# A change to a kernel

A Trainium2 kernel in Tile. Each change is traced through the code before it is run; then its result is given, and at the end why.

## The inputs

From the reference program:

~~~python
D_MODEL = 2048
BATCH = 1
SEQ = 256
DEPTH = 2
N_EVEN = (DEPTH + 1) // 2
N_ODD = DEPTH // 2
N_MEM = 256
ROPE_THETA = 500000.0
ROT_FRAC = 4
EPS = 1e-6
Q_BLOCK = 128
MLA_HEADS = 8
MLA_Q_RANK = 512
MLA_KV_RANK = 256
MLA_NOPE = 128
MLA_ROPE = 64
MLA_V = 128
MOBA_HEADS = 8
MOBA_DH = 128
MOBA_BLOCK = 256
MOBA_TOPK = 3
MOBA_QCHUNK = 32
SWA_HEADS = 16
SWA_KV_HEADS = 2
SWA_DH = 64
SWA_WINDOW = 128
DIL_HEADS = 6
DIL_DH = 128
DIL_PATTERNS = ((128, 1), (512, 4), (2048, 16))
MEM_HEADS = 4
MEM_DH = 128
MEMQ_W = MEM_HEADS * MEM_DH
EVEN_VW = MLA_HEADS * MLA_V + MOBA_HEADS * MOBA_DH + MEMQ_W
EVEN_SPLITS = (MLA_Q_RANK, MLA_KV_RANK, MLA_ROPE, 3 * MOBA_HEADS * MOBA_DH, MEMQ_W, EVEN_VW)
EVEN_IN = sum(EVEN_SPLITS)
ODD_VW = SWA_HEADS * SWA_DH + DIL_HEADS * DIL_DH + MEMQ_W
ODD_SPLITS = ((SWA_HEADS + 2 * SWA_KV_HEADS) * SWA_DH, 3 * DIL_HEADS * DIL_DH, MEMQ_W, ODD_VW)
ODD_IN = sum(ODD_SPLITS)
kernel_name = "hybrid_mla_moba_swa_dilated_memory"
def setup_inputs(seed: int = 0) -> dict:
    key = jax.random.key(seed)
    ks = jax.random.split(key, 20)
    def dense(k, shape):
        return jax.random.normal(k, shape, jnp.float32) * shape[-2] ** -0.5
    def gain(k, shape):
        return 1.0 + 0.02 * jax.random.normal(k, shape, jnp.float32)
    return {
        "x": jax.random.normal(ks[0], (BATCH, SEQ, D_MODEL), jnp.float32),
        "mem": jax.random.normal(ks[1], (BATCH, N_MEM, D_MODEL), jnp.float32),
        "ev_norm_g": gain(ks[2], (N_EVEN, D_MODEL)),
        "ev_w_in": dense(ks[3], (N_EVEN, D_MODEL, EVEN_IN)),
        "ev_q_norm_g": gain(ks[4], (N_EVEN, MLA_Q_RANK)),
        "ev_w_uq": dense(ks[5], (N_EVEN, MLA_Q_RANK, MLA_HEADS * (MLA_NOPE + MLA_ROPE))),
        "ev_kv_norm_g": gain(ks[6], (N_EVEN, MLA_KV_RANK)),
        "ev_w_ukv": dense(ks[7], (N_EVEN, MLA_KV_RANK, MLA_HEADS * (MLA_NOPE + MLA_V))),
        "ev_mem_norm_g": gain(ks[8], (N_EVEN, D_MODEL)),
        "ev_w_mem_kv": dense(ks[9], (N_EVEN, D_MODEL, 2 * MEMQ_W)),
        "ev_w_out": dense(ks[10], (N_EVEN, EVEN_VW, D_MODEL)),
        "od_norm_g": gain(ks[11], (N_ODD, D_MODEL)),
        "od_w_in": dense(ks[12], (N_ODD, D_MODEL, ODD_IN)),
        "od_sinks": 0.5 * jax.random.normal(ks[13], (N_ODD, SWA_HEADS), jnp.float32),
        "od_mem_norm_g": gain(ks[14], (N_ODD, D_MODEL)),
        "od_w_mem_kv": dense(ks[15], (N_ODD, D_MODEL, 2 * MEMQ_W)),
        "od_w_out": dense(ks[16], (N_ODD, ODD_VW, D_MODEL)),
        "final_norm_g": gain(ks[17], (D_MODEL,)),
    }
def setup_inputs(seed=0):
    import zlib
    import numpy as np
    out = dict(_drawn_inputs(seed))
    spreads = {}
    factors = {'ev_norm_g': 8.0,
     'ev_q_norm_g': 8.0,
     'ev_kv_norm_g': 8.0,
     'ev_mem_norm_g': 8.0,
     'od_norm_g': 8.0,
     'od_sinks': 180.256,
     'od_mem_norm_g': 8.0,
     'final_norm_g': 22.65}
    for name, (base, spread) in spreads.items():
        noise = np.random.default_rng([zlib.crc32(name.encode()), seed]).standard_normal(out[name].shape)
        drawn = base * np.exp(spread * noise) if base else spread * noise
        out[name] = __import__('jax').numpy.asarray(drawn.astype(out[name].dtype))
    for name, factor in factors.items():
        out[name] = (out[name] * factor).astype(out[name].dtype)
    return out
~~~

## The kernel

This version passes the check below. Parts that the changes do not touch are left out, as marked.

~~~python
from collections import deque
from contextlib import ExitStack
import numpy as np
import concourse.bass as bass
import concourse.tile as tile
from concourse import mybir
from concourse._compat import with_exitstack
F32 = mybir.dt.float32
F32R = mybir.dt.float32r
AF = mybir.ActivationFunctionType
OP = mybir.AluOpType
PSUM = bass.MemoryType.PSUM
DRAM = bass.MemoryType.DRAM
S = 256
D = 2048
EPS = 1e-6
NEG = -1e30
HB = 4
RB = 4
AHEAD = HB - 1
NQK = 11
NBIG = 4
NSPL = 4
XIN, XSQ, MSQ = 9, 16, 24
LEAD = 32
WCOLS, BCOL = 1088, 24
def _cols(start, n=128):
    return np.arange(start, start + n)
class Grp:
    def __init__(self, kind, parts, order=None):
        self.kind, self.parts = kind, parts
        if kind == "b":
            if order is None:
                (_, cols, kt, _), = parts
                order = [(0, m, k) for m in range(len(cols)) for k in range(kt)]
            self.order = order
            assert len(order) % 8 == 0
            self.sizes = [1024] * (len(order) // 8)
        else:
            self.mat, self.cols, self.kt, self.rows = parts[0]
            self.nc = len(self.cols)
            self.sizes = [2 * self.nc] * (self.kt // 2)
    def pack(self, mats):
        if self.kind == "a":
            w = mats[self.mat] if self.rows is None else mats[self.mat][self.rows]
            w = w[:, self.cols].reshape(self.kt // 2, 2, 128, self.nc)
            return w.transpose(0, 2, 1, 3).reshape(-1)
        out = np.empty((len(self.order), 128, 128), np.float32)
        for i, (mat, cols, kt, rows) in enumerate(self.parts):
            w = mats[mat] if rows is None else mats[mat][rows]
            w = w[:, np.concatenate(cols)].reshape(kt, 128, len(cols), 128)
            at = [j for j, t in enumerate(self.order) if t[0] == i]
            out[at] = w[[self.order[j][2] for j in at], :, [self.order[j][1] for j in at], :]
        return out.reshape(-1, 8, 128, 128).transpose(0, 2, 1, 3).reshape(-1)
# ... lines 55 to 57 left out
def _gate0(kt):
    return _cols(4416 + kt * 128)
def _rows1():
    r = []
    for k in KORD1:
        if k < 8:
            r.append(np.concatenate([_cols(k * 64, 64), _cols((k + 8) * 64, 64)]))
        else:
            r.append(_cols(k * 128))
    return np.concatenate(r)
def _gate1(kt):
    if kt < 8:
        return 4096 + np.concatenate([_cols(kt * 64, 64), _cols((kt + 8) * 64, 64)])
    return 4096 + _cols(kt * 128)
def _plan():
    p = []
    def add(name, kind, mat, cols, kt, rows=None, order=None):
        p.append((name, Grp(kind, [(mat, cols, kt, rows)], order)))
# ... lines 76 to 135 left out
NLAY = 1280
G_EV, G_EVM, G_OD, G_ODM, G_Q, G_KV = 0, 16, 32, 48, 64, 68
def _consts():
    f = np.float32
    def tab(rot):
        inv = (f(1.0) / (f(500000.0) ** (np.arange(0, rot, 2, dtype=f) / f(rot)))).astype(f)
        ang = (np.arange(S, dtype=f)[:, None] * inv[None, :]).astype(f)
        return np.cos(ang).T.astype(f), np.sin(ang).T.astype(f)
# ... lines 144 to 159 left out
    dist = qi - ki
    def blocks(m):
        return np.concatenate([m[0:128, 0:128], m[128:256, 0:256]], axis=1)
    l0[:, 512:896] = blocks(np.where(dist >= 0, f(0), f(NEG)))
    l1 = c[:, C_LAY + NLAY:]
    c16, s16 = tab(16)
    l1[:, 0:256] = 1.0
    for p in range(128):
        r = p % 64
        if r < 16:
            l1[p, 0:256] = c16[r % 8]
            l1[p, 256:512] = -s16[r % 8] if r < 8 else s16[r % 8]
    l1[:, 512:896] = blocks(np.where((dist >= 0) & (dist <= 127), f(0), f(NEG)))
    cnt = ((dist >= 0) & (dist <= 128)).astype(f) + ((dist >= 0) & (dist % 4 == 0)) \
        + ((dist >= 0) & (dist % 16 == 0))
    ln = np.log(np.maximum(cnt, 1.0).astype(np.float64)) * np.sqrt(128.0)
    l1[:, 896:1280] = blocks(np.where(cnt > 0, ln, NEG).astype(f))
    return c
@with_exitstack
def body(ctx, tc, xr, xT, memT, memr, wall, gains, fing, sinks, consts, out):
    nc = tc.nc
    plan = _plan()
    pers = ctx.enter_context(tc.tile_pool(name="pers", bufs=1))
    wp = ctx.enter_context(tc.tile_pool(name="wp", bufs=1))
    work = ctx.enter_context(tc.tile_pool(name="work", bufs=1))
    small = ctx.enter_context(tc.tile_pool(name="small", bufs=1))
    ps = ctx.enter_context(tc.tile_pool(name="ps", bufs=1, space=PSUM))
    dram = ctx.enter_context(tc.tile_pool(name="dram", bufs=1, space=DRAM))
    ctx.enter_context(tc.manual_schedule())
    class Free:
        def __init__(self, name, n, shape, pool=None, dt=F32):
            self.name = name
            self.free = deque((pool or pers).tile(shape, dt, name=f"{name}{i}") for i in range(n))
            self.low = n
        def get(self):
            assert self.free, f"no {self.name} left"
            t = self.free.popleft()
            self.low = min(self.low, len(self.free))
            return t
        def put(self, t):
            self.free.append(t)
    pers.tile([128, LEAD], F32, name="lead")
    bufA = pers.tile([128, 18, 512], F32R, name="bufA")
    bufB = pers.tile([128, 20, 512], F32R, name="bufB")
    cst = small.tile([128, C_LAY], F32, name="cst")
    lay = small.tile([128, NLAY], F32, name="lay")
    gn = small.tile([128, 70], F32, name="gn")
    snk = small.tile([128, 2, 16], F32, name="snk")
    ones = small.tile([128, 128], F32, name="ones")
    warm = small.tile([128, 2], F32, name="warm")
    mhalf = small.tile([128, 2], F32, name="mhalf")
    Rm = small.tile([128, 256], F32, name="Rm")
    rm = small.tile([128, 2], F32, name="rm")
    kpe = [None, bufA[:, 16, :], bufA[:, 17, :]]
    kc = [None, bufB[:, 16, :]]
    vz = small.tile([128, 2, 128], F32, name="vz")
    vzr = bufB[:, 19, :].rearrange("p (a s c) -> p a s c", a=2, s=2)
    qk = Free("qk", NQK, [128, 256])
    big = Free("big", NBIG, [128, 1024])
    vr = Free("vr", 2, [128, 1024], dt=F32R)
    spl = Free("spl", NSPL, [128, 512], dt=F32R)
    osg = qk
    banks = Free("at", 4, [128, 512], ps)
    ident = cst[:, C_ID:C_ID + 128]
    x1d = dram.tile([4, 128, 1024], F32, name="x1d")
    def wtile(tag, n=256, bufs=2):
        return (small if n < 256 else work).tile([128, n], F32, name=tag, tag=tag, bufs=bufs)
    sizes, offs, kinds = [], [], []
    first = {}
    o = 0
    for name, g in plan:
        first[name] = len(sizes)
        for s in g.sizes:
            sizes.append(s)
            kinds.append(g.kind)
            offs.append(o)
            o += 128 * s
    npieces = len(sizes)
    inserts = {}
    for j in range(4):
# ... lines 240 to 254 left out
    for i in range(npieces):
        stream += inserts.get(i, [])
        if i not in early:
            stream.append(("w", i))
    X, XB = {}, {}
    st8 = {"dma": 0, "use": 0, "inflight": 0}
    raws, splits = {}, {}
    def issue(it):
        if it[0] in "we":
            i = it[1]
            n = sizes[i]
            t = wp.tile([128, 1024], F32, name="raw", tag="raw", bufs=RB)
            src = bass.AP(tensor=wall.tensor, offset=wall.offset + offs[i], ap=[[n, 128], [1, n]])
            nc.sync.dma_start(t[:, :n], src)
            raws[it] = t
        elif it[0] in "mq":
            t = wp.tile([128, 1024], F32, name="raw", tag="raw", bufs=RB)
# ... lines 272 to 274 left out
        elif it[0] == "g":
            for h in range(4):
                t = qk.get()
                GF.append(t)
                nc.sync.dma_start(t, bass.AP(tensor=fing.tensor, offset=fing.offset + 256 * (4 * it[1] + h),
                                             ap=[[0, 128], [1, 256]]))
        elif it[0] == "c":
            nc.sync.dma_start(cst, consts[:, 0:C_LAY])
            nc.sync.dma_start(lay, consts[:, C_LAY:C_LAY + NLAY])
            nc.sync.dma_start(snk[:, 0, :], bass.AP(tensor=sinks.tensor, offset=sinks.offset, ap=[[0, 128], [1, 16]]))
        else:
            t = big.get()
            nc.sync.dma_start(t, (None, xr, x1d)[it[1]][it[2]])
            X[it[1], it[2]] = t.rearrange("p (t c) -> p t c", t=2)
            XB[it[1], it[2]] = t
    def dma_ahead():
        while st8["dma"] < len(stream):
            if st8["dma"] == 1:
                nc.sync.dma_start(gn, gains)
            it = stream[st8["dma"]]
            if it[0] in "wemq":
                if st8["inflight"] == RB:
                    return
                st8["inflight"] += 1
            issue(it)
            st8["dma"] += 1
    later = []
    def consume(it, late=False):
        if it[0] in "we":
# ... lines 304 to 309 left out
            else:
                c = BCOL if kinds[i] == "b" else 0
                hi, lo = (wp.tile([128, WCOLS], F32R, name=h, tag=h, bufs=HB)[:, c:c + 1024] for h in ("hi", "lo"))
            nc.scalar.activation(hi[:, :n], raw[:, :n], AF.Copy)
            splits[i] = (hi, lo)
            def sub():
                nc.vector.tensor_tensor(lo[:, :n], raw[:, :n], hi[:, :n].bitcast(F32), op=OP.subtract)
                st8["inflight"] -= 1
                dma_ahead()
# ... lines 319 to 322 left out
        elif it[0] == "m":
# ... lines 324 to 326 left out
            for k in range(4):
                kt = 4 * j + k
                m = raw[:, 256 * k:256 * (k + 1)]
                g = gn[:, gc + kt:gc + kt + 1]
                nc.scalar.activation(dst[:, kt, 0:256], m, AF.Copy, scale=g)
                nc.vector.scalar_tensor_tensor(dst[:, kt, 256:512], m, g, dst[:, kt, 0:256].bitcast(F32),
                                               op0=OP.mult, op1=OP.subtract)
# ... lines 334 to 341 left out
    GF, nsq = [], [0, 0]
    def ensure(n, late=False):
        n = min(n, npieces)
        while n not in splits and st8["use"] < len(stream) and (n < npieces):
            it = stream[st8["use"]]
            consume(it, late and it == ("w", n))
            st8["use"] += 1
            dma_ahead()
    def sumsq(acc, src, first):
        if first:
            nc.scalar.activation(acc, src, AF.Square)
        else:
            n = src.shape[-1]
            t = wtile("sq", 512, 1)
            nc.scalar.activation(t[:, 0:n], src, AF.Square)
            nc.vector.tensor_tensor(acc, acc, t[:, 0:n], op=OP.add)
    active, queue = [], deque()
    ctl = {"i": 0, "gap": 0, "pace": 5, "max": 4, "heads": 0}
    def launch(g):
        active.append(g)
    def head(g):
        ctl["heads"] += 1
        yield from g
        ctl["heads"] -= 1
    def run_bg():
        ctl["gap"] += 1
        if queue and ctl["heads"] < ctl["max"] and ctl["gap"] >= ctl["pace"]:
            active.append(head(queue.popleft()))
            ctl["gap"] = 0
        for g in list(active):
            try:
                next(g)
            except StopIteration:
                active.remove(g)
    mmring = deque()
    def mmtile():
        if len(mmring) == 4:
            mmring.popleft()["force"]()
        mmring.append({})
        return ps.tile([128, 512], F32, name="mm", tag="mm", bufs=4), mmring[-1]
    def g_evac(slots, evac):
        it = evac()
        left = [1]
        def force():
            if left:
                left.clear()
                for _ in it:
                    pass
        for r in slots:
            r["force"] = force
        yield
        while left:
            try:
                next(it)
# ... lines 396 to 399 left out
    def step(halves):
        i = ctl["i"]
        ensure(i)
        done = []
        halves(*splits[i], 0, done)
        while later:
            later.pop(0)()
        for g in done:
# ... lines 408 to 411 left out
        del splits[i]
        ensure(i + AHEAD, True)
        for g in done:
            launch(g)
        run_bg()
        ctl["i"] = i + 1
    pos = {"g": 0}
    def run(name, xv, evac):
# ... lines 420 to 423 left out
        if g.kind == "b":
# ... lines 425 to 427 left out
            def piece(chunk):
                def mm(hi, lo, half, done):
                    for s, (u, m, kt) in list(enumerate(chunk))[4 * half:4 * half + 4]:
# ... lines 431 to 435 left out
                        c = slice(128 * s, 128 * s + 128)
                        nc.tensor.matmul(p, hi[:, c], x, start=kt == 0, stop=False, skip_group_check=True)
                        nc.tensor.matmul(p[:, 0:256], lo[:, c], x[:, 0:256], start=False,
                                         stop=last, skip_group_check=True)
# ... lines 440 to 444 left out
        else:
            n = g.nc
            def piece(k0):
                def mm(hi, lo, half, done):
# ... lines 449 to 454 left out
                    for t in range(2):
                        p = cur[t][0][:, 0:n]
                        xh = x[:, 128 * t:128 * t + 128]
                        xl = x[:, 256 + 128 * t:256 + 128 * t + 128]
                        nc.tensor.matmul(p, xh, hi[:, w], start=kt == 0, stop=False, skip_group_check=True)
                        nc.tensor.matmul(p, xh, lo[:, w], start=False, stop=False, skip_group_check=True)
                        nc.tensor.matmul(p, xl, hi[:, w], start=False, stop=kt == g.kt - 1,
                                         skip_group_check=True)
                    if kt == g.kt - 1:
                        done.append(g_evac([cur[0][1], cur[1][1]], lambda: evac(0, [cur[0][0], cur[1][0]])))
# ... lines 465 to 467 left out
    def fold(p, o, R=None):
        t = wtile("tmp", bufs=2)
        nc.scalar.activation(t, p[:, 256:512], AF.Copy)
        yield
        nc.vector.tensor_tensor(o, p[:, 0:256], t, op=OP.add)
        if R is not None:
            nc.vector.tensor_tensor(o, o, R, op=OP.mult)
    def split(src, dst):
        hi, lo = (dst[:, 0], dst[:, 1]) if len(dst.shape) == 3 else (dst[:, 0:256], dst[:, 256:512])
        nc.scalar.activation(hi, src, AF.Copy)
        yield
        nc.vector.tensor_tensor(lo, src, hi.bitcast(F32), op=OP.subtract)
    SH16 = [(i + 16) % 32 for i in range(32)]
    SH8 = [i ^ 8 if i < 16 else i for i in range(32)]
    def rope(t, cs, sn, n, mask):
        sw = wtile("rope", bufs=1)
        nc.vector.stream_shuffle(sw[0:n], t[0:n], mask)
        nc.gpsimd.tensor_tensor(t[0:n], t[0:n], cs[0:n], op=OP.mult)
        nc.gpsimd.tensor_tensor(sw[0:n], sw[0:n], sn[0:n], op=OP.mult)
        def add():
            yield
            nc.vector.tensor_tensor(t[0:n], t[0:n], sw[0:n], op=OP.add)
        launch(add())
    def rope32(t):
        rope(t, cst[:, C_R32C:C_R32C + 256], cst[:, C_R32S:C_R32S + 256], 32, SH16)
    def rope_l(t, mask):
        rope(t, lay[:, 0:256], lay[:, 256:512], 128, mask)
    def rsqrt(s, n, r, w=2):
        nc.vector.tensor_scalar(s[:, 0:w], s[:, 0:w], 1.0 / n, EPS, op0=OP.mult, op1=OP.add)
        nc.gpsimd.tensor_tensor(s[:, 2:2 + w], s[:, 0:w], mhalf[:, 0:w], op=OP.pow)
        yield
        nc.vector.tensor_tensor(s[:, 4:4 + w], s[:, 2:2 + w], s[:, 2:2 + w], op=OP.mult)
        nc.vector.tensor_tensor(s[:, 4:4 + w], s[:, 4:4 + w], s[:, 0:w], op=OP.mult)
        nc.vector.tensor_scalar(s[:, 4:4 + w], s[:, 4:4 + w], -0.5, 1.5, op0=OP.mult, op1=OP.add)
        nc.vector.tensor_tensor(r, s[:, 4:4 + w], s[:, 2:2 + w], op=OP.mult)
    def g_bcast(col, pb, R):
        rb = wtile("rb", 256, 1)
        for t in range(2):
            nc.vector.tensor_scalar(rb[:, 128 * t:128 * t + 128], ones, col[:, t:t + 1], None, op0=OP.mult)
        yield
        yield
        yield
        for t in range(2):
            nc.tensor.matmul(pb[:, 128 * t:128 * t + 128], rb[:, 128 * t:128 * t + 128], ident,
                             start=True, stop=True)
        yield
        nc.scalar.activation(R, pb[:, 0:256], AF.Copy)
        banks.put(pb)
    def g_rms(acc, n, R):
        while not banks.free:
            yield
        pc = banks.get()
        for t in range(2):
            for h in range(2):
                nc.tensor.matmul(pc[:, t:t + 1], acc[:, 256 * h + 128 * t:256 * h + 128 * t + 128], ones[:, 0:1],
                                 start=h == 0, stop=h == 1)
        s = wtile("st", 8, 8)
        yield
        nc.vector.tensor_tensor(s[:, 0:2], pc[:, 0:2], rx, op=OP.mult)
        nc.vector.tensor_tensor(s[:, 0:2], s[:, 0:2], rx, op=OP.mult)
        yield from rsqrt(s, n, s[:, 6:8])
        nc.vector.tensor_tensor(s[:, 6:8], s[:, 6:8], rx, op=OP.mult)
        yield from g_bcast(s[:, 6:8], pc, R)
    def g_rows(u, acc, n, col, R):
        while nsq[u] < 4:
            yield
        yield
        yield from g_rstd(acc, col, n)
        yield
        while not banks.free:
            yield
        yield from g_bcast(col, banks.get(), R)
    def scaled_split(t, gcol, R, dst):
        g = gn[:, gcol:gcol + 1]
        nc.gpsimd.tensor_tensor(t, t, R, op=OP.mult)
        yield
        nc.scalar.activation(dst[:, 0:256], t, AF.Copy, scale=g)
        yield
        nc.vector.scalar_tensor_tensor(dst[:, 256:512], t, g, dst[:, 0:256].bitcast(F32),
                                       op0=OP.mult, op1=OP.subtract)
    def rowsq(src, acc):
        nc.scalar.activation(wtile("sq", 512, 1), src, AF.Square, accum_out=acc)
    def g_rstd(ss, r, n):
        s = wtile("st", 8, 8)
        nc.vector.tensor_reduce(s[:, 0:2], ss[:, :, 0:4], axis=mybir.AxisListType.X, op=OP.add)
        yield from rsqrt(s, n, r)
    def g_xnorm(xi, r, dst, flag):
        def quarter(j):
            xn = X.pop((xi, j))
            for t in range(2):
                nc.vector.tensor_scalar(xn[:, t, :], xn[:, t, :], r[:, t:t + 1], None, op0=OP.mult)
            for _ in range(4):
                yield
            while len(banks.free) < 2:
                yield
            bs = [banks.get(), banks.get()]
            for h in range(2):
                for k in range(2):
                    for t in range(2):
                        c = 256 * h + 128 * k
                        nc.tensor.transpose(bs[h][:, 256 * k + 128 * t:256 * k + 128 * t + 128],
                                            xn[:, t, c:c + 128], ident)
            big.put(XB.pop((xi, j)))
            yield
            for h in range(3):
                for k in range(2):
                    kt = 4 * j + 2 * h + k
                    if h < 2:
                        nc.scalar.activation(dst[:, kt, 0:256], bs[h][:, 256 * k:256 * k + 256], AF.Copy,
                                             scale=gn[:, G_OD + kt:G_OD + kt + 1])
                    if h > 0:
                        kt -= 2
                        nc.vector.scalar_tensor_tensor(
                            dst[:, kt, 256:512], bs[h - 1][:, 256 * k:256 * k + 256], gn[:, G_OD + kt:G_OD + kt + 1],
                            dst[:, kt, 0:256].bitcast(F32), op0=OP.mult, op1=OP.subtract)
                        flag.append(kt)
                if h > 0:
                    banks.put(bs[h - 1])
                if h < 2:
                    yield
        for j in range(4):
            launch(quarter(j))
            for _ in range(5):
                yield
    Y, SG, OT = {}, {}, {}
    def put_y(kt, y):
        dst, done = Y["buf"][:, kt, :], Y["done"]
        yield from split(y, dst)
        done.add(kt)
    def g_finish(kt, po):
        if kt in SG:
            sg = SG.pop(kt)
            y = wtile("y", bufs=1)
            nc.vector.tensor_tensor(y, po[:, 0:256], sg, op=OP.mult)
            osg.put(sg)
            banks.put(po)
            yield
            yield from put_y(kt, y)
        else:
            t = osg.get()
            nc.scalar.activation(t, po[:, 0:256], AF.Copy)
            banks.put(po)
            OT[kt] = t
    def g_gate(kt, gf):
        yield
        e = wtile("e", bufs=2)
        nc.scalar.activation(e, gf, AF.Tanh, scale=0.5)
        nc.scalar.activation(e, e, AF.Copy, bias=0.5, scale=0.5)
        yield
        if kt in OT:
            o_ = OT.pop(kt)
            nc.gpsimd.tensor_tensor(gf, gf, o_, op=OP.mult)
            y = wtile("y", bufs=1)
            nc.vector.tensor_tensor(y, gf, e, op=OP.mult)
            osg.put(o_)
            yield
            yield from put_y(kt, y)
        else:
            t = osg.get()
            nc.gpsimd.tensor_tensor(t, gf, e, op=OP.mult)
            SG[kt] = t
    def gate_evac(kts, R=None):
        def evac(m, p):
            gf = wtile("gf", bufs=2)
            yield from fold(p, gf, R)
            launch(g_gate(kts[m], gf))
        return evac
    CUTS3 = (slice(0, 128), slice(128, 384))
    CUTS2 = (slice(0, 256), slice(256, 512))
    def g_softmax(sc, cuts, mask, scale, sink, out):
        P = wtile("P", 512, 4)
        s = wtile("st", 8, 8)
        out.append(P)
        if mask is None:
            nc.vector.tensor_reduce(s[:, 0:2], sc.rearrange("p (t k) -> p t k", t=2),
                                    axis=mybir.AxisListType.X, op=OP.max)
        else:
            for t, c in enumerate(cuts):
                nc.vector.tensor_tensor_reduce(P[:, c], sc[:, c], mask[:, c], 1.0, -3.0e38, OP.add, OP.max,
                                               s[:, t:t + 1])
        if sink is None:
            nc.vector.tensor_scalar(s[:, 2:4], s[:, 0:2], -scale, None, op0=OP.mult)
        else:
            nc.vector.tensor_scalar(s[:, 2:4], s[:, 0:2], -scale, snk[:, 1, sink:sink + 1],
                                    op0=OP.mult, op1=OP.min)
        yield
        src = sc if mask is None else P
        for t, c in enumerate(cuts):
            nc.scalar.activation(P[:, c], src[:, c], AF.Exp, bias=s[:, 2 + t:3 + t], scale=scale,
                                 accum_out=s[:, 4 + t:5 + t])
        if sink is not None:
            nc.scalar.activation(s[:, 6:8], s[:, 2:4], AF.Exp, bias=snk[:, 0, sink:sink + 1])
        yield
        if sink is not None:
            nc.vector.tensor_tensor(s[:, 4:6], s[:, 4:6], s[:, 6:8], op=OP.add)
        nc.vector.reciprocal(s[:, 6:8], s[:, 4:6])
        yield
        c0, c1 = cuts
        nc.scalar.activation(P[:, c1], P[:, c1], AF.Copy, scale=s[:, 7:8])
        nc.vector.tensor_scalar(P[:, c0], P[:, c0], s[:, 6:7], None, op0=OP.mult)
        yield
        yield
        yield
    def g_transposed(P, pt, blocks, out):
        for dst, b in enumerate(blocks):
            nc.tensor.transpose(pt[:, 128 * dst:128 * dst + 128], P[:, 128 * b:128 * b + 128], ident)
        T = work.tile([128, 512], F32R, name="PT", tag="PT", bufs=2)
        n = 128 * len(blocks)
        if n == 512:
            while not spl.free:
                yield
            hi, lo = T, spl.get()
            out.append((hi, lo))
        else:
            hi, lo = T[:, 0:256], T[:, 256:512]
            out.append((hi, lo, P[:, 256:n]))
        m = hi.shape[-1]
        yield
        nc.scalar.activation(hi, pt[:, 0:m], AF.Copy)
        if m < n:
            nc.scalar.activation(P[:, m:n], pt[:, m:n], AF.Copy)
        yield
        nc.vector.tensor_tensor(lo, pt[:, 0:m], hi.bitcast(F32), op=OP.subtract)
        yield
        yield
    def g_split(raws, out):
        while len(spl.free) < len(raws):
            yield
        gs = []
        for t, r, c in raws:
            u = spl.get()
            out.append(u)
            gs.append(split(t[r, c:256], u.rearrange("p (s c) -> p s c", s=2)[r, :, c:256]))
        for g in gs:
            next(g)
        yield
        for g in gs:
            next(g, None)
        yield
        yield
    def mm3(o, q, k, q0, first=True, last=True):
        for i, (a, b) in enumerate(((0, 0), (0, 256), (256, 0))):
            nc.tensor.matmul(o, q[:, a + q0:a + q0 + 128], k[:, b:b + 256], start=first and i == 0,
                             stop=last and i == 2, skip_group_check=True)
    def mm1(o, q, k, first=True, last=True):
        nc.tensor.matmul(o, q[:, 0:128], k[:, 0:128], start=first, stop=last, skip_group_check=True)
    def pv3(po, v, T, st, sp):
        for i, (a, b) in enumerate(((0, 0), (0, 1), (1, 0))):
            nc.tensor.matmul(po, v[a], T[b], start=st and i == 0, stop=sp and i == 2, skip_group_check=True)
    def pv_causal(po, v, T, st=True, sp=True):
        pv3(po[:, 0:256], v[0:2], T[0:2], st, False)
        nc.tensor.matmul(po[:, 128:256], v[2], T[2], start=False, stop=sp, skip_group_check=True)
    class Val:
        def __init__(self, n, mem=False, u=None):
            self.n, self.ready, self.given = n, True, u is not None
            self.us = [u] if self.given else [vr.get() for _ in range(1 + mem)]
            self.parts = [(u[:, 0:512], u[:, 512:1024]) for u in self.us]
            self.second = None if mem else big.get()
        def head(self, c):
            c = slice(c, c + 128)
            return [v[:, c] for v in (*self.parts[0], self.second)]
        def both(self, c, t):
            return [v[:, c:c + 128] for v in self.parts[t]]
        def drop(self):
            self.n -= 1
            if self.n == 0:
                if not self.given:
                    for u in self.us:
                        vr.put(u)
                if self.second is not None:
                    big.put(self.second)
    ALL = slice(0, 128)
    def g_causal(kt, raws, pe, V, vo, mask, scale, free):
        R = []
        yield from g_split([(t, r, (128, 0, 128)[i]) for i, (t, r) in enumerate(raws)], R)
        while not banks.free:
            yield
        b = banks.get()
        mm1(b[:, 0:128], raws[0][0], raws[1][0], True, pe is None)
        if pe is not None:
            mm1(b[:, 0:128], raws[2][0], pe[0], False, True)
        mm3(b[:, 128:384], R[0], R[1], 128, True, pe is None)
        if pe is not None:
            mm3(b[:, 128:384], R[2], pe[1], 128, False, True)
        for t in R:
            spl.put(t)
        for t in free:
            qk.put(t)
        yield
        P, T = [], []
        yield from g_softmax(b, CUTS3, mask, scale, None, P)
        yield from g_transposed(P[0], b, (0, 1, 2), T)
        pv_causal(b, V.head(vo), T[0])
        V.drop()
        yield
        yield from g_finish(kt, b)
    def g_swa(j, q, kc, scale):
        B, P, T, R = [], [], [], []
        yield from g_split([(q, ALL, 128)], R)
        while len(banks.free) < 2:
            yield
        for s in range(2):
            B.append(banks.get())
        rows = slice(0, 64), slice(64, 128)
        for s, r in enumerate(rows):
            mm1(B[s][:, 0:128], q[r], kc[0][r])
        for s, r in enumerate(rows):
            mm3(B[s][:, 128:384], R[0][r], kc[1][r], 128)
        spl.put(R[0])
        qk.put(q)
        yield
        gs = [g_softmax(B[s], CUTS3, lay[:, 512:896], scale, j + 8 * s, P) for s in range(2)]
        for _ in range(6):
            for g in gs:
                next(g)
            yield
        gs = [g_transposed(P[s], B[s], (0, 1, 2), T) for s in range(2)]
        for _ in range(4):
            for g in gs:
                next(g)
            yield
        for s in range(2):
            pv_causal(B[0], (vzr[:, 0, s], vzr[:, 1, s], vz[:, s]), T[s], s == 0, s == 1)
        banks.put(B[1])
        yield
        yield from g_finish(j, B[0])
    def g_mem(kt, q, k, V, vo, layer1=False):
        lag = 0 if V.ready else 2 * (kt - 16)
        while not V.ready:
            yield
        for _ in range(lag):
            yield
        R = []
        yield from g_split([(q, ALL, 0), (k, ALL, 0)], R)
        qk.put(q)
        if layer1:
            qk.put(k)
        else:
            km_drop()
        while not banks.free:
            yield
        b = banks.get()
        for t in range(2):
            mm3(b[:, 256 * t:256 * t + 256], R[0], R[1], 128 * t)
        for t in R:
            spl.put(t)
        yield
        P, T = [], []
        yield from g_softmax(b, CUTS2, None, 128.0 ** -0.5, None, P)
        yield from g_transposed(P[0], b, (0, 2, 1, 3), T)
        for h in range(2):
            pv3(b[:, 0:256], V.both(vo, h), [t[:, 256 * h:256 * h + 256] for t in T[0]], h == 0, h == 1)
        spl.put(T[0][1])
        V.drop()
        yield
        yield from g_finish(kt, b)
    def after(n, g):
        for _ in range(n):
            yield
        yield from g
    def v_evac(V, c0=0, n=512, r=None):
        def evac(m, cur):
            src = [p[:, c0:c0 + n] for p in cur]
            hi, lo = (v[:, 0:n] for v in V.parts[0])
            for o, t in ((hi, 0), (V.second[:, 0:n], 1)):
                if r is None:
                    nc.scalar.activation(o, src[t], AF.Copy)
                else:
                    nc.scalar.activation(o, src[t], AF.Copy, scale=r[:, t:t + 1])
            yield
            if r is None:
# ... lines 839 to 842 left out
    def vm_split(V, src):
        for t in range(2):
            nc.scalar.activation(V.parts[t][0], src[t], AF.Copy, scale=rm[:, t:t + 1])
        yield
        for t in range(2):
            hi, lo = V.parts[t]
            nc.vector.scalar_tensor_tensor(lo, src[t], rm[:, t:t + 1], hi.bitcast(F32), op0=OP.mult, op1=OP.subtract)
    nc.vector.memset(ones, 1.0)
    nc.scalar.activation(warm, ones[:, 0:2], AF.Exp)
    nc.gpsimd.memset(mhalf, -0.5)
    nc.gpsimd.memset(vz, 0.0)
    for i in range(2):
        nc.gpsimd.memset(kpe[1 + i][64 - 64 * i:128 - 64 * i].bitcast(F32), 0.0)
    dma_ahead()
    def xv(buf):
        return lambda kt: buf[:, kt, :]
    def nv(buf, flag):
        def x(kt):
            while kt not in flag:
                run_bg()
            return buf[:, kt, :]
        return x
    KM = [None] * 4
    KB = [big.get()]
    def km_evac(m, p):
        KM[m] = KB[0][:, 256 * m:256 * m + 256]
        yield from fold(p, KM[m])
    def km_drop():
        KB.append(None)
        if len(KB) == 5:
            big.put(KB[0])
    ss = small.tile([128, 2, 5], F32, name="ss")
    ssm = small.tile([128, 2, 4], F32, name="ssm")
    Rx = small.tile([128, 256], F32, name="Rx")
    Rc = small.tile([128, 256], F32, name="Rc")
    rx = small.tile([128, 2], F32, name="rx")
    QM = [None] * 4
    rflag = []
    def g_r0():
        yield from g_rows(0, ss, D, rx, Rx)
        rflag.append(1)
    def g_m0():
        yield from g_rows(1, ssm, D, rm, Rm)
        while len(VM) < 2:
            yield
        for h in range(4):
# ... lines 889 to 896 left out
    VM = []
    def vm0_evac(m, cur):
        t = big.get()
        for i in range(2):
            nc.scalar.activation(t[:, 512 * i:512 * i + 512], cur[i], AF.Copy)
        yield
        VM.append(Val(4, True))
        VM[0].ready = False
        VM.append(t)
    launch(g_r0())
    launch(g_m0())
    for _ in range(2):
# ... lines 909 to 913 left out
    def qm0_evac(m, p):
        QM[m] = qk.get()
        yield from fold(p, QM[m])
        launch(g_q0(m))
    def g_q0(m):
        while not rflag:
            yield
        yield
        nc.vector.tensor_tensor(QM[m], QM[m], Rx, op=OP.mult)
        queue.append(after(3, g_mem(YM + m, QM[m], KM[m], VM[0], 128 * m)))
    def qm_evac(m, p):
        QM[m] = qk.get()
        yield from fold(p, QM[m])
        queue.append(after(3, g_mem(YM + m, QM[m], KM[m], VM[0], 128 * m, True)))
    Y["buf"], Y["done"] = bufB, set()
    YM = 16
    run("qm0", xv(bufA), qm0_evac)
    CR = [None] * 6
# ... lines 932 to 934 left out
        for _ in range(3):
# ... lines 936 to 939 left out
        gs = [scaled_split(CR[m], gc + i, Rc, bufB[:, 8 + m, :]) for i, m in enumerate(ms)]
# ... lines 941 to 947 left out
    HALF = slice(0, 64), slice(64, 128)
    def g_kpe(t):
        gs = [split(t[r], kpe[1 + i][r]) for i, r in enumerate(HALF)]
        for g in gs:
            next(g)
        yield
        for g in gs:
            next(g, None)
        yield
        nc.scalar.activation(t[HALF[1], 128:256], t[HALF[1], 0:128], AF.Copy)
        for i, r in enumerate(HALF):
            nc.gpsimd.memset(t[HALF[1 - i], 128 * i:128 * i + 128], 0.0)
# ... lines 960 to 982 left out
    QN, QR, KN = [None] * 8, [None] * 4, [None] * 8
    causal = lay[:, 512:896]
    def mla_group(g):
        V = Val(4)
        h0 = 4 * g
        run(f"ukvv{g}", ckv, v_evac(V))
        def kn(m, p):
            KN[h0 + m] = qk.get()
            yield from fold(p, KN[h0 + m])
# ... lines 992 to 1012 left out
    for g in range(2):
        V = Val(4)
        run(f"bv{g}", xv(bufA), v_evac(V, r=rx))
        KH = {}
        def kq_evac(base, V=V, KH=KH):
            def evac(m, p):
                h = base + m // 2
                t = qk.get()
                yield from fold(p, t, Rx)
                rope32(t)
                KH[m] = t
                if m % 2:
                    queue.append(after(3, g_causal(8 + h, [(t, ALL), (KH[m - 1], ALL)], None, V, 128 * (h % 4), causal,
                                                   128.0 ** -0.5, [t, KH[m - 1]])))
            return evac
        run(f"bqk{g}", xv(bufA), kq_evac(4 * g))
    run("gC0", xv(bufA), gate_evac(range(8, 16), Rx))
    def yv(order):
        buf, done = Y["buf"], Y["done"]
        def x(k):
            kt = order[k]
            while kt not in done:
                run_bg()
            return buf[:, kt, :]
        return x
    def wo_evac(xi, j):
        def evac(m, cur):
            x = X[xi, j]
            for t in range(2):
                nc.vector.tensor_tensor(x[:, t, :], cur[t], x[:, t, :], op=OP.add)
            yield
            for t in range(2):
                rowsq(x[:, t, :], ss[:, t, j:j + 1])
            if xi == 1:
                nc.sync.dma_start(x1d[j], XB[xi, j])
            else:
                for t in range(2):
                    final_gain(x[:, t, :], x[:, t, :], j)
        return evac
    def final_gain(o, x, j):
        for h in range(2):
            c = slice(256 * h, 256 * h + 256)
            nc.gpsimd.tensor_tensor(o[:, c], x[:, c], GF[2 * j + h], op=OP.mult)
# ... lines 1056 to 1061 left out
    def g_x1():
        yield
        yield
        yield from g_rstd(ss, rx, D)
        yield from g_xnorm(1, rx, bufB, x1flag)
    launch(g_x1())
    def km1_evac(m, p):
        KM[m] = qk.get()
        yield from fold(p, KM[m])
        yield
        nc.vector.tensor_tensor(KM[m], KM[m], Rm, op=OP.mult)
    run("mk1", xv(bufA), km1_evac)
    VM[:] = [Val(4, True)]
    run("mv1", xv(bufA), lambda m, cur: vm_split(VM[0], cur))
    Y["buf"], Y["done"] = bufA, set()
    YM = 14
    run("qm1", nv(bufB, x1flag), qm_evac)
    V0 = Val(3, u=bufB[:, 17:19, :].rearrange("p a b -> p (a b)"))
    v0_evac = v_evac(V0, 128, 384)
    nc.scalar.activation(bufB[:, 19, :], cst[:, 0:512], AF.Copy, scale=0.0)
    def v1a_evac(m, cur):
        yield from v0_evac(m, cur)
        for s in range(2):
            c = slice(64 * s, 64 * s + 64)
            nc.vector.tensor_copy(vz[:, s, c], cur[1][:, c])
            nc.vector.tensor_copy(vzr[:, 0, s, c], cur[0][:, c])
            nc.vector.tensor_tensor(vzr[:, 1, s, c], cur[0][:, c], vzr[:, 0, s, c].bitcast(F32), op=OP.subtract)
    run("v1a", xv(bufB), v1a_evac)
    def kc_evac(m, p):
        t = kc[0] = qk.get()
        yield from fold(p, t)
        rope_l(t, SH8)
        launch(after(3, split(t, kc[1])))
    def qc_evac(j):
        def evac(m, p):
            t = qk.get()
            yield from fold(p, t)
            rope_l(t, SH8)
            queue.append(after(3, g_swa(j, t, kc, 64.0 ** -0.5)))
        return evac
# ... lines 1102 to 1108 left out
    KD = {}
    def d_evac(h):
        def evac(m, p):
            t = qk.get()
            yield from fold(p, t)
            rope32(t)
            KD[m] = t
            if m % 2:
                queue.append(after(3, g_causal(8 + h, [(t, ALL), (KD[m - 1], ALL)], None, V0 if h < 3 else V1,
                                               128 * (h % 3), lay[:, 896:1280], 128.0 ** -0.5,
                                               [t, KD[m - 1]])))
        return evac
    for h in range(6):
        run(f"d{h}", xv(bufB), d_evac(h))
        if h < 3:
            run(f"g1{8 + h}", xv(bufB), gate_evac([4 + h]))
    qk.put(kc[0])
    run("gC1", xv(bufB), gate_evac((7, 8, 9, 10, 11, 12, 13)))
    for j in range(3):
        run(f"wo1{j}", yv(KORD1), wo_evac(2, j))
    def g_last(t, p, lag):
        for _ in range(lag):
            yield
        x = X[2, 3][:, t, :]
        s = wtile("st", 8, 8)
        q = wtile("P", 512, 4)
        lo, hi = slice(0, 256), slice(256, 512)
        for c in (lo, hi):
            nc.vector.tensor_tensor(x[:, c], p[:, c], x[:, c], op=OP.add)
        nc.scalar.activation(q[:, lo], x[:, lo], AF.Square, accum_out=ss[:, t, 3:4])
        nc.vector.tensor_tensor_reduce(q[:, hi], x[:, hi], x[:, hi], 1.0, 0.0, OP.mult, OP.add, ss[:, t, 4:5])
        nc.vector.tensor_reduce(s[:, 0:1], ss[:, t, :], axis=mybir.AxisListType.X, op=OP.add)
        yield
        a, b, u = s[:, 0:1], s[:, 1:2], s[:, 2:3]
        nc.vector.tensor_scalar(a, a, 1.0 / D, EPS, op0=OP.mult, op1=OP.add)
        nc.gpsimd.tensor_tensor(b, a, mhalf[:, 0:1], op=OP.pow)
        yield
        nc.vector.scalar_tensor_tensor(u, b, a, b, op0=OP.mult, op1=OP.mult)
        nc.vector.tensor_scalar(u, u, -0.5, 1.5, op0=OP.mult, op1=OP.add)
        r = rx[:, t:t + 1]
        nc.vector.tensor_tensor(r, u, b, op=OP.mult)
        yield
        def leave(j, c, e):
            o = X[2, j][:, t, c]
            if j == 3:
                for h in range(c.start // 256, c.stop // 256):
                    k = slice(256 * h, 256 * h + 256)
                    nc.vector.scalar_tensor_tensor(x[:, k], x[:, k], r, GF[6 + h], op0=OP.mult, op1=OP.mult)
            elif e is nc.scalar:
                nc.scalar.activation(o, o, AF.Copy, scale=r)
            else:
                nc.vector.tensor_scalar(o, o, r, None, op0=OP.mult)
            (nc.sync if e is nc.vector else nc.scalar).dma_start(
                out[j][:, 512 * t + c.start:512 * t + c.stop], o)
# ... lines 1163 to 1168 left out
    y1 = yv(KORD1)
    n = len(plan[-1][1].sizes)
    for t in range(2):
        p, slot = mmtile()
        slot["force"] = lambda: None
        for i in range(n):
            ensure(npieces - n + i)
            hi, lo = splits[npieces - n + i]
            for h in range(2):
# ... lines 1178 to 1180 left out
                xl = x[:, 256 + 128 * t:256 + 128 * t + 128]
                nc.tensor.matmul(p, xh, hi[:, w], start=i + h == 0, stop=False, skip_group_check=True)
                nc.tensor.matmul(p, xh, lo[:, w], start=False, stop=False, skip_group_check=True)
                nc.tensor.matmul(p, xl, hi[:, w], start=False, stop=i + h == n, skip_group_check=True)
                while later:
                    later.pop(0)()
                if h:
                    ensure(npieces - n + i + AHEAD, True)
                run_bg()
        if t == 0:
            launch(g_last(0, p, 2))
    while active:
        run_bg()
    for _ in g_last(1, p, 0):
        pass
def _t_layout(a):
    return np.ascontiguousarray(a.T.reshape(4, 4, 128, S).transpose(0, 2, 1, 3).reshape(4, 128, 4 * S))
def _row_layout(a):
    return np.ascontiguousarray(a.reshape(2, 128, 4, 512).transpose(2, 1, 0, 3).reshape(4, 128, 1024))
def kernel(**inputs):
# ... lines 1201 to 1220 left out
    args = [nc.dram_tensor("in_" + k, v.shape, mybir.dt.from_np(v.dtype), kind="ExternalInput").ap()
            for k, v in arrays.items()]
    args.append(nc.dram_tensor("out", (4, 128, 4 * S), F32, kind="ExternalOutput").ap())
# ... lines 1224 to 1229 left out
~~~

## The check

Each version is built for the chip and then run in the instruction-level simulator with its race detector on. The run must end, and the outputs must be finite and agree with the reference within bounds. A version can fail by a data race, a semaphore race, a deadlock, NaN or inf, wrong values, a read of memory that it has not written, or a refusal by the build. The simulator fills memory that was never written with NaN and refuses most reads of bytes that still belong to an earlier tile. Tile gives a tile its slot at its first write; tiles of one tag take their slots in the order in which the code first writes them, while other ready work may be reordered; a deadlock over slots is found when the kernel is built. The race detector takes semaphore waits and drains, with what follows from them, as order. Queue order serves between TensorE's matmuls and transposes, except in the row-tile case below; on another engine it does not order a compute instruction's write after an earlier compute instruction's read, whatever the distance. It also counts as data races, when nothing orders them, two engines on one PSUM bank and 32-partition quadrant, reads included; two matmuls from different row tiles of one tiling mode into one bank and quadrant; and two Pool instructions in which different Q7 cores both read or both write the same 16 partitions, the cores being counted from each operand's start partition. A wait on an engine's compute instruction covers its earlier compute instructions. Most reads of SBUF or PSUM bytes last written under another tensor's name are refused, padding included.

## Change 1, to the kernel above

~~~diff
--- before.py
+++ after.py
@@ -18,11 +18,12 @@
 HB = 4
 RB = 4
 AHEAD = HB - 1
-NQK = 11
+NQK = 17
 NBIG = 4
 NSPL = 4
 XIN, XSQ, MSQ = 9, 16, 24
 LEAD = 32
+WAIT = 10
 WCOLS, BCOL = 1088, 24
 def _cols(start, n=128):
     return np.arange(start, start + n)
@@ -219,6 +220,8 @@
     vr = Free("vr", 2, [128, 1024], dt=F32R)
     spl = Free("spl", NSPL, [128, 512], dt=F32R)
     osg = qk
+    pp = Free("P", 5, [128, 512], work)
+    ptp = Free("PT", 4, [128, 512], work, F32R)
     banks = Free("at", 4, [128, 512], ps)
     ident = cst[:, C_ID:C_ID + 128]
     x1d = dram.tile([4, 128, 1024], F32, name="x1d")
@@ -356,14 +359,23 @@
             nc.scalar.activation(t[:, 0:n], src, AF.Square)
             nc.vector.tensor_tensor(acc, acc, t[:, 0:n], op=OP.add)
     active, queue = [], deque()
-    ctl = {"i": 0, "gap": 0, "pace": 5, "max": 4, "heads": 0}
+    ctl = {"i": 0, "gap": 0, "pace": 5, "max": 4, "heads": 0, "tick": 0, "meet": -1}
     def launch(g):
         active.append(g)
     def head(g):
         ctl["heads"] += 1
         yield from g
         ctl["heads"] -= 1
+    def g_call():
+        ctl["meet"] = ctl["tick"] + 1
+        yield
+    def g_meet():
+        for _ in range(WAIT):
+            if ctl["meet"] == ctl["tick"]:
+                return
+            yield
     def run_bg():
+        ctl["tick"] += 1
         ctl["gap"] += 1
         if queue and ctl["heads"] < ctl["max"] and ctl["gap"] >= ctl["pace"]:
             active.append(head(queue.popleft()))
@@ -521,7 +533,7 @@
             for h in range(2):
                 nc.tensor.matmul(pc[:, t:t + 1], acc[:, 256 * h + 128 * t:256 * h + 128 * t + 128], ones[:, 0:1],
                                  start=h == 0, stop=h == 1)
-        s = wtile("st", 8, 8)
+        s = wtile("st", 8, 16)
         yield
         nc.vector.tensor_tensor(s[:, 0:2], pc[:, 0:2], rx, op=OP.mult)
         nc.vector.tensor_tensor(s[:, 0:2], s[:, 0:2], rx, op=OP.mult)
@@ -548,7 +560,7 @@
     def rowsq(src, acc):
         nc.scalar.activation(wtile("sq", 512, 1), src, AF.Square, accum_out=acc)
     def g_rstd(ss, r, n):
-        s = wtile("st", 8, 8)
+        s = wtile("st", 8, 16)
         nc.vector.tensor_reduce(s[:, 0:2], ss[:, :, 0:4], axis=mybir.AxisListType.X, op=OP.add)
         yield from rsqrt(s, n, r)
     def g_xnorm(xi, r, dst, flag):
@@ -634,10 +646,8 @@
         return evac
     CUTS3 = (slice(0, 128), slice(128, 384))
     CUTS2 = (slice(0, 256), slice(256, 512))
-    def g_softmax(sc, cuts, mask, scale, sink, out):
-        P = wtile("P", 512, 4)
-        s = wtile("st", 8, 8)
-        out.append(P)
+    def g_softmax(sc, cuts, mask, scale, sink, P):
+        s = wtile("st", 8, 16)
         if mask is None:
             nc.vector.tensor_reduce(s[:, 0:2], sc.rearrange("p (t k) -> p t k", t=2),
                                     axis=mybir.AxisListType.X, op=OP.max)
@@ -668,10 +678,9 @@
         yield
         yield
         yield
-    def g_transposed(P, pt, blocks, out):
+    def g_transposed(P, pt, blocks, T, out):
         for dst, b in enumerate(blocks):
             nc.tensor.transpose(pt[:, 128 * dst:128 * dst + 128], P[:, 128 * b:128 * b + 128], ident)
-        T = work.tile([128, 512], F32R, name="PT", tag="PT", bufs=2)
         n = 128 * len(blocks)
         if n == 512:
             while not spl.free:
@@ -740,9 +749,10 @@
     def g_causal(kt, raws, pe, V, vo, mask, scale, free):
         R = []
         yield from g_split([(t, r, (128, 0, 128)[i]) for i, (t, r) in enumerate(raws)], R)
-        while not banks.free:
-            yield
-        b = banks.get()
+        while not (banks.free and pp.free):
+            yield
+        b, P = banks.get(), pp.get()
+        yield from g_call()
         mm1(b[:, 0:128], raws[0][0], raws[1][0], True, pe is None)
         if pe is not None:
             mm1(b[:, 0:128], raws[2][0], pe[0], False, True)
@@ -754,20 +764,28 @@
         for t in free:
             qk.put(t)
         yield
-        P, T = [], []
         yield from g_softmax(b, CUTS3, mask, scale, None, P)
-        yield from g_transposed(P[0], b, (0, 1, 2), T)
+        yield from g_meet()
+        while not ptp.free:
+            yield
+        T, PT = [], ptp.get()
+        yield from g_transposed(P, b, (0, 1, 2), PT, T)
+        yield from g_meet()
         pv_causal(b, V.head(vo), T[0])
+        pp.put(P)
+        ptp.put(PT)
         V.drop()
         yield
         yield from g_finish(kt, b)
     def g_swa(j, q, kc, scale):
-        B, P, T, R = [], [], [], []
+        B, T, R = [], [], []
         yield from g_split([(q, ALL, 128)], R)
-        while len(banks.free) < 2:
+        while len(banks.free) < 2 or len(pp.free) < 2:
             yield
         for s in range(2):
             B.append(banks.get())
+        P = [pp.get() for s in range(2)]
+        yield from g_call()
         rows = slice(0, 64), slice(64, 128)
         for s, r in enumerate(rows):
             mm1(B[s][:, 0:128], q[r], kc[0][r])
@@ -776,19 +794,28 @@
         spl.put(R[0])
         qk.put(q)
         yield
-        gs = [g_softmax(B[s], CUTS3, lay[:, 512:896], scale, j + 8 * s, P) for s in range(2)]
+        gs = [g_softmax(B[s], CUTS3, lay[:, 512:896], scale, j + 8 * s, P[s]) for s in range(2)]
         for _ in range(6):
             for g in gs:
                 next(g)
             yield
-        gs = [g_transposed(P[s], B[s], (0, 1, 2), T) for s in range(2)]
+        yield from g_meet()
+        while len(ptp.free) < 2:
+            yield
+        PT = [ptp.get() for s in range(2)]
+        gs = [g_transposed(P[s], B[s], (0, 1, 2), PT[s], T) for s in range(2)]
         for _ in range(4):
             for g in gs:
                 next(g)
             yield
         for s in range(2):
-            pv_causal(B[0], (vzr[:, 0, s], vzr[:, 1, s], vz[:, s]), T[s], s == 0, s == 1)
+            pv3(B[0][:, 0:256], (vzr[:, 0, s], vzr[:, 1, s]), T[s][0:2], s == 0, False)
+        for s in range(2):
+            nc.tensor.matmul(B[0][:, 128:256], vz[:, s], T[s][2], start=False, stop=s == 1, skip_group_check=True)
         banks.put(B[1])
+        for s in range(2):
+            pp.put(P[s])
+            ptp.put(PT[s])
         yield
         yield from g_finish(j, B[0])
     def g_mem(kt, q, k, V, vo, layer1=False):
@@ -804,20 +831,24 @@
             qk.put(k)
         else:
             km_drop()
-        while not banks.free:
-            yield
-        b = banks.get()
+        while not (banks.free and pp.free):
+            yield
+        b, P = banks.get(), pp.get()
         for t in range(2):
             mm3(b[:, 256 * t:256 * t + 256], R[0], R[1], 128 * t)
         for t in R:
             spl.put(t)
         yield
-        P, T = [], []
         yield from g_softmax(b, CUTS2, None, 128.0 ** -0.5, None, P)
-        yield from g_transposed(P[0], b, (0, 2, 1, 3), T)
+        while not ptp.free:
+            yield
+        T, PT = [], ptp.get()
+        yield from g_transposed(P, b, (0, 2, 1, 3), PT, T)
         for h in range(2):
             pv3(b[:, 0:256], V.both(vo, h), [t[:, 256 * h:256 * h + 256] for t in T[0]], h == 0, h == 1)
         spl.put(T[0][1])
+        pp.put(P)
+        ptp.put(PT)
         V.drop()
         yield
         yield from g_finish(kt, b)
@@ -1130,8 +1161,8 @@
         for _ in range(lag):
             yield
         x = X[2, 3][:, t, :]
-        s = wtile("st", 8, 8)
-        q = wtile("P", 512, 4)
+        s = wtile("st", 8, 16)
+        q = pp.get()
         lo, hi = slice(0, 256), slice(256, 512)
         for c in (lo, hi):
             nc.vector.tensor_tensor(x[:, c], p[:, c], x[:, c], op=OP.add)
~~~

### Trace

1. The diff, in order.
 - Constants: `NQK` goes from 11 to 17, so six more [128, 256] fp32 tiles in `pers`. `WAIT = 10` is new.
 - `pp`: five [128, 512] fp32 tiles in `work`. `ptp`: four [128, 512] F32R tiles in `work`.
 - `ctl` gains `tick` and `meet`. `g_call`, `g_meet` and a tick count in `run_bg` are new.
 - Tag `st` goes from 8 to 16 bufs at every printed site.
 - `g_softmax` and `g_transposed` take P and T as arguments. Tag `P` (4 bufs) and tag `PT` (2 bufs) go.
 - `g_causal`, `g_swa` and `g_mem` get and put P and PT. The first two also call and meet. The P·V order in `g_swa` changes.
 - `g_last` takes `q = pp.get()`.

2. New pools and names. `Free` makes `(pool or pers).tile(shape, dt, name=f"{name}{i}")`, so P0 to P4 and PT0 to PT3 are distinct names, made by the call that already makes `qk0` and the rest. PSUM is untouched: four `at` banks plus four `mm` banks make eight.

3. First writes of P. In the masked case `tensor_tensor_reduce` writes P[:, 0:128] and P[:, 128:384], and the transposes read blocks 0, 1 and 2, columns 0 to 383. In `g_mem`, Exp writes both cuts, 0:512, and blocks 0, 2, 1, 3 are read. For `n` = 384, `hi` is T[:, 0:256], `lo` is T[:, 256:512], and P[:, 256:384] is rewritten from `pt` before use as `T[2]`. For `n` = 512, `hi` is all of PT and `lo` is an `spl` tile. Every read byte has its writer under the same tile name.

4. Does handing back P and PT early let a later head overwrite them? `pp.put(P)` and `ptp.put(PT)` come in the code after the last matmul that reads them, so the next writer is a later instruction on the same tile. Tile records that write-after-read and emits the semaphore. This closes.

5. Generator counts in `g_swa`. `g_softmax` yields 1 + 1 + 1 + 3 = 6 times and is driven 6 times. `g_transposed` with 384 columns yields 4 times and is driven 4 times. `P[s]` is now a tile and matches the new parameter. `T` receives two tuples (hi, lo, P part) in order s = 0, 1.

6. The reordered matmuls in `g_swa`. Before: pv3(0), vz(0), pv3(1), vz(1). Now: pv3(0), pv3(1), vz(0), vz(1), on `B[0]`. Only pv3 of s = 0, i = 0 has `start=True`; it writes columns 0:256 and clears the bank's bits once. The remaining matmuls add into columns whose bits are set. `stop=s == 1` falls on the last matmul. The sum has the same terms.

7. `g_meet`. A head that runs `g_call` at tick t sets meet to t + 1. A waiter at t + 1 returns; without a call it yields ten times and goes on. It is bounded and holds no slot that it alone could release, so it adds delay and no cycle.

8. Pool waits. At most four heads run. A causal head holds one P, an swa head two, a mem head one. Three swa heads would want six of five; the third waits while holding one `spl` tile, and the first two finish. PT holders go straight on, except `g_mem`, which may wait for `spl`. The `spl` holders wait for a bank and a P: with two mem heads holding two banks and two Ps, two banks and three Ps are still there. No cycle is found.

9. Delay effects. Heads last up to about 20 ticks longer, so `qk`, `vr` and `big` stay held longer, and `qk.put(kc[0])` must still follow the last swa head. `mla_group`, `run` and several spans are partly left out, so the exact tick of each release cannot be formed. The put goes to the right end of the deque and `get` pops the left, which gives further slack. No failure follows from the printed lines.

10. `g_last`. It takes two P tiles and never puts them back. By then `yv(KORD1)` has waited for every `kt`, whose heads put their P before `g_finish`. Five are free and two are taken. This closes.

11. Space, since six `qk`, one P and two PT are added: 6·1024 + 2048 + 2·2048 = 12288 B per partition, plus 256 B for `st`. All SBUF pools are opened through `ctx` and live together.
 - `pers`: lead 128, bufA 18·2048 = 36864, bufB 20·2048 = 40960, qk 17·1024 = 17408, big 16384, vr 8192, spl 8192. Sum 128128.
 - `wp`: raw 4·4096 = 16384; hi and lo 2·4·1088·4 = 34816. Sum 51200.
 - `work`, in the printed lines: tmp 2048, rope 1024, sq 2048, rb 1024, y 1024, e 2048, gf 2048, P 10240, PT 8192. Sum 29696.
 - `small`: `lay` 5120; `cst` at least 2048, since `cst[:, 0:512]` is read (C_LAY is set in left-out lines); ones 512; vz, Rm, Rx and Rc 1024 each; st 16·32 = 512; gn 280; snk 128; and a few narrow tiles. At least about 12800.
 The total is at least 128128 + 51200 + 29696 + 12800 = 221824 B, about 216.6 KiB.

12. Against the limit. The Trainium skill's SBUF page gives 224 KiB active per partition on trn2, less 16 KiB of DMA-descriptor scratch: about 208 KiB, 212992 B. By the same count the version before the change comes to at least 221824 − 12544 = 209280 B, some 3.6 KiB under that figure. The changed version is over by roughly 8.8 KiB. Does any hunk free space? The removed tags P and PT are already replaced in the sum, and nothing else shrinks. A build that gives up the scratch, or enough of it, would leave room; `kernel` is left out, so that setting is not visible.

13. Weighing. Dataflow, PSUM grouping, generator counts and slot waits hold in the printed lines. The space total passes the stated usable size by far more than the uncertainty in `cst`, and that would be met at the build, before any run. The remaining doubt is whether the left-out build code keeps the scratch. The forecast is a refusal for lack of SBUF space.

Verdict before the run: the build refuses it (chance of passing: 42 in 100).

### Result

The version deadlocked.

~~~text
DeadlockException: Deadlock detected!
Tile y_2267 (needed by I-2268, InstTensorTensor from kernel.py::613) is waiting for a slot of tag 'y' (without tag= or offset=, a tile's tag is its name) of pool 'work' (bufs=1); all of that tag's slots are held by y_2265.
Tile raw_2306 (needed by I-2307, InstDMACopy from kernel.py::271) is waiting for a slot of tag 'raw' (without tag= or offset=, a tile's tag is its name) of pool 'wp' (bufs=4); all of that tag's slots are held by raw_2127, raw_2176, raw_2217, raw_2263.
Tile mm_2329 (needed by I-2330, InstMatmult from kernel.py::449) is waiting for a slot of tag 'mm' (without tag= or offset=, a tile's tag is its name) of pool 'ps' (bufs=4); all of that tag's slots are held by mm_2192, mm_2211, mm_2257, mm_2279.
If the tiles on a line above must be live at the same time, raise bufs= for their tag or give some of them another tag.
  line 1255, in kernel: with tile.TileContext(nc) as tc:
~~~

## Trying a fix

The first line of the message is the fault. `y_2267` belongs to `I-2268`, at line 613, the multiply in `g_finish`; counted from the hunk header, that is its `nc.vector.tensor_tensor(y, po[:, 0:256], sg, op=OP.mult)`. Tag `y` has one slot, held by `y_2265`. A `y` lives over three ticks: multiply, `activation` in `split`, then the subtract. The numbers leave room for only one instruction, `I-2266`, between the two tiles, so in the code the second multiply precedes both readers of the first, and on VectorE the releasing subtract queues behind it. The new `yield from g_meet()` before `pv_causal` likely brought this about: parked heads leave on one tick and reach `g_finish` together. The `raw` and `mm` lines follow from the stalled VectorE. A repair needs a slot per head, four by `ctl["max"]`; `g_gate` shares the tag and needs the same count.

~~~diff
--- before.py
+++ after.py
@@ -610,5 +610,5 @@
         if kt in SG:
             sg = SG.pop(kt)
-            y = wtile("y", bufs=1)
+            y = wtile("y", bufs=4)
             nc.vector.tensor_tensor(y, po[:, 0:256], sg, op=OP.mult)
             osg.put(sg)
@@ -630,5 +630,5 @@
             o_ = OT.pop(kt)
             nc.gpsimd.tensor_tensor(gf, gf, o_, op=OP.mult)
-            y = wtile("y", bufs=1)
+            y = wtile("y", bufs=4)
             nc.vector.tensor_tensor(y, gf, e, op=OP.mult)
             osg.put(o_)
~~~

Four slots let four heads write `y` before the first subtract, and the Python order of the code does not move. A gate joining four heads on one tick would still need a fifth slot, which is unlikely. The cost is 3072 B per partition in `work`, on a total the trace already puts at 216.6 KiB or more; it fits only if most of the 224 KiB is usable. Another tag may have the same fault hidden behind this one. Chance of passing: 72 in 100.

The patched version was refused by the build.

~~~text
ValueError: Not enough space for pool "small" with 13.125 kb per partition, max_allocated=0 in MemoryType.SB. There was 10.71875 kb per partition left
  Pool allocated at kernel.py:186
  line 1256, in kernel: body(tc, *args)
~~~

### A second try, on top of the first

The first cause is not refuted: the refusal comes before slots are checked. The patch fell short on space. Pool `small` needs 13.125 KiB and 10.71875 KiB is left. The patch gave tag `y` three more [128, 256] fp32 slots, 3 KiB, so one slot left 13.71875 KiB, only 0.59375 KiB spare; even a second slot, 1 KiB, is too much. The change took the rest, with `NQK = 17`, `pp` and `ptp`. A repair can free coincident heads from tag `y` without adding space. `g_finish` owns `sg`, and `g_gate` owns `o_`, which is last read by the Pool multiply. Both are full [128, 256] `qk` tiles, so the products can go there, with `osg.put` moved behind `put_y`. Tag `y` then vanishes, and its original 1 KiB pays for one more `qk` tile against the longer hold.

~~~diff
--- before.py
+++ after.py
@@ -19,5 +19,5 @@
 RB = 4
 AHEAD = HB - 1
-NQK = 17
+NQK = 18
 NBIG = 4
 NSPL = 4
@@ -610,10 +610,9 @@
         if kt in SG:
             sg = SG.pop(kt)
-            y = wtile("y", bufs=4)
-            nc.vector.tensor_tensor(y, po[:, 0:256], sg, op=OP.mult)
+            nc.vector.tensor_tensor(sg, po[:, 0:256], sg, op=OP.mult)
+            banks.put(po)
+            yield
+            yield from put_y(kt, sg)
             osg.put(sg)
-            banks.put(po)
-            yield
-            yield from put_y(kt, y)
         else:
             t = osg.get()
@@ -630,9 +629,8 @@
             o_ = OT.pop(kt)
             nc.gpsimd.tensor_tensor(gf, gf, o_, op=OP.mult)
-            y = wtile("y", bufs=4)
-            nc.vector.tensor_tensor(y, gf, e, op=OP.mult)
+            nc.vector.tensor_tensor(o_, gf, e, op=OP.mult)
+            yield
+            yield from put_y(kt, o_)
             osg.put(o_)
-            yield
-            yield from put_y(kt, y)
         else:
             t = osg.get()
~~~

No slot of tag `y` is left to wait for, and the new writes are ordered by Tile on `sg` and `o_`. Dropping four `y` slots and adding one `qk` tile gives back 3 KiB: 13.71875 KiB for 13.125. The new risk is the assert in `Free.get`, since each product holds its `qk` tile about two ticks longer and several may coincide, against one added tile. Another tag may still hide a like deadlock. Chance of passing: 77 in 100.

The patched version passed the check.

The run confirms that the fault is gone and that `small` fits; a chip has not run the patched version. The patch cures the fault for the check: no `y` slot remains to wait for. It gives up no part of the change, only holds `qk` tiles longer. "A repair needs a slot per head" is false: this one needs none. Whether the eighteenth `qk` tile was needed was not tested alone.

## Why change 1 failed

The deciding rule is Tile's slot at first write, with the wait named in the message. The deadlock shows that the releasing subtract, later in the code, did not move ahead of the second multiply under `tc.manual_schedule()`. Before the change, heads started at least `pace` = 5 ticks apart, which normally kept the three-tick windows apart; `g_meet` lets parked heads leave on one tick, which likely removed that spacing; no run tried the change without it.

On a chip. The build stops while the instructions are being ordered, so no program exists and nothing reaches a chip.

The trace in hindsight. Step 7 went wrong: "it adds delay and no cycle". It tested whether `g_meet` could wait for ever and did not ask what the released heads do together. Its words "holds no slot that it alone could release" do not hold for the waiting head, which keeps its P and its bank or banks. Step 8 counted only the `Free` pools and closed with "No cycle is found", though the one-slot tag `y`, its two call sites and `ctx.enter_context(tc.manual_schedule())` are all printed. Its "PT holders go straight on, except `g_mem`" is false as well, since `g_causal` holds its PT through its second `g_meet`. Step 9's "No failure follows from the printed lines" overlooks the same tag, and step 13's claim that slot waits "hold in the printed lines" is false for the same reason.

Step 11 adds up correctly to 221824 B as a lower bound; the overrun in step 12 is 8832 B, which is about 8.6 KiB and not 8.8. The build did refuse the version, but for the deadlock; the lack of space drawn from 208 KiB was a false reason. The first try's refusal shows how close the real limit lay: without its three added `y` slots, 608 B were spare. The patched version drops the one `y` slot and adds one `qk` tile, 1024 B each, so its total equals the failing version's, and it builds. Step 12 itself noted that a build without the scratch would have room, yet the forecast rested on the space refusal.

To carry over. When a change lets independent generators resume on the same tick, or within the life of each other's tiles, under a manual schedule, count for every tag they write afterwards how many tiles are first written before the last read of the earliest one comes in the code. Where that exceeds the tag's `bufs`, ask whether the read that frees the slot is held behind the write that waits for it. Include small tags that the diff does not touch, not only the pools it adds.
